# A change to a kernel

A Trainium2 kernel in raw Bass. Each change is traced through the code before it is run; then its result is given, and at the end why.

## The inputs

From the reference program:

~~~python
D_MODEL = 1024
BATCH = 1
SEQ = 512
DEPTH = 1
CHUNK = 64
Q_BLOCK = 128
MEM_LEN = 256
EPS = 1e-6
SSM_WIDTH = D_MODEL
SSM_GROUP = 16
SSM_GROUPS = SSM_WIDTH // SSM_GROUP
SSM_STATE = 64
DT_MIN = 1e-3
DT_MAX = 1e-1
DA_HEADS = 8
DA_HEAD_DIM = D_MODEL // (2 * DA_HEADS)
DA_V_DIM = 2 * DA_HEAD_DIM
DA_QK_WIDTH = DA_HEADS * 2 * DA_HEAD_DIM
DA_WIDTH = DA_HEADS * DA_V_DIM
ROPE_THETA = 10000.0
XA_HEADS = 4
XA_HEAD_DIM = D_MODEL // XA_HEADS
D_FF = 4 * D_MODEL
COL_SSM = SSM_WIDTH
COL_Q = COL_SSM + DA_QK_WIDTH
COL_K = COL_Q + DA_QK_WIDTH
COL_V = COL_K + DA_WIDTH
IN_COLS = COL_V + 2 * D_MODEL
F32 = jnp.float32
DEPTH_2 = 2
N_BRANCH = 4
BRANCH_WIDTH = D_MODEL // N_BRANCH
HEAD_DIM = 64
NSA_HEADS = BRANCH_WIDTH // HEAD_DIM
NSA_CMP_LEN = 32
NSA_CMP_STRIDE = 16
NSA_CMP_HIDDEN = 2 * HEAD_DIM
NSA_SEL_LEN = 64
NSA_N_SEL = 16
NSA_WINDOW = 512
NSA_FORCE_BONUS = 1.0e4
POOL_WINDOWS = (2, 4, 8, 16)
POOL_GROUP = BRANCH_WIDTH // len(POOL_WINDOWS)
CONV_WIDTH = 3
def setup_inputs(seed=0):
    out = dict(first_inputs(seed))
    for name, value in second_inputs(seed + 1).items():
        if name != "x":
            out[name + "_2"] = value
    return out
def setup_inputs(seed=0):
    import zlib
    import numpy as np
    out = dict(_drawn_inputs(seed))
    spreads = {}
    factors = {'b_gate': 8.0,
     'ssm_lambda_re': 64.0,
     'ssm_lambda_im': 26.776,
     'ssm_log_dt': 27.16,
     'ssm_b_re': 38.184,
     'ssm_b_im': 37.8,
     'ssm_c_re': 37.68,
     'ssm_c_im': 37.496,
     'b_glu': 8.0,
     'da_lambda_k2': 2.72,
     'fox_f_bias_2': 34.28,
     'cmp_pos_2': 7.67,
     'cmp_b1_2': 43.005,
     'cmp_b2_2': 25.975,
     'pool_scale_2': 2.956}
    for name, (base, spread) in spreads.items():
        noise = np.random.default_rng([zlib.crc32(name.encode()), seed]).standard_normal(out[name].shape)
        drawn = base * np.exp(spread * noise) if base else spread * noise
        out[name] = __import__('jax').numpy.asarray(drawn.astype(out[name].dtype))
    for name, factor in factors.items():
        out[name] = (out[name] * factor).astype(out[name].dtype)
    return out
~~~

## The kernel

This version passes the check below. Parts that the changes do not touch are left out, as marked.

~~~python
from contextlib import ExitStack
import numpy as np
import concourse.bass as bass
from concourse import mybir
F32 = mybir.dt.float32
F32R = mybir.dt.float32r
ALU = mybir.AluOpType
ACT = mybir.ActivationFunctionType
AX = mybir.AxisListType
P = 128
D = 1024
T = 512
KT = D // P
TT = T // P
MEM = 256
EPS = 1e-6
MASKED = -1e30
HEADS = 8
DH = 64
GROUPS, STATE, GW = 64, 64, 16
PAIRS = GROUPS // 2
PPB = 4
LO, HI = 16, 32
LAM_INIT = 0.8 - 0.6
XH = 4
XD = D // XH
LAYERS = 2
NH = 4
CMP_LEN, CMP_STRIDE = 32, 16
NC = (T - CMP_LEN) // CMP_STRIDE + 1
NBR = 4
Q_U, Q_HEAD, Q_GB = 0, 2, 10
Q_GLU, Q_DA, Q_SSM, Q_MIX = 12, 14, 16, 18
Q_KX, Q_VX, Q_XQ, Q_XO = 20, 22, 24, 26
Q_FF, Q_L2 = 28, 44
FF_ORDER = ((1, 0), (1, 1), (2, 0), (1, 2), (2, 1), (1, 3), (2, 2), (2, 3))
S_H0, S_YSG, S_YA, S_MEMN, S_YS2, S_MG, S_HX, S_OX, S_HF, S_L2 = (KT * i for i in range(10))
S_H, S_OBR, S_ACC, SL = (KT * i for i in range(4))
QL = 19
Q_END = Q_L2 + LAYERS * QL
V_MIX_PRE, V_BGATE, V_SSMD, V_BGLU, V_MIX_POST = 0, 8, 24, 32, 40
V_X_PRE, V_MEM, V_X_POST, V_FF_PRE, V_FF_POST = 48, 56, 64, 72, 80
V_HEADNORM, V_LQ1, V_LK1, V_LQ2, V_LK2, V_FINAL = 88, 89, 90, 91, 92, 93
V_LRE, V_LIM, V_LDT = 101, 133, 165
V_END = 197
L_NORM, L_POOL, L_CONV, L_FBIAS, L_B1, L_B2K = 0, 8, 10, 16, 17, 19
L_END = 20
C_ID, C_CAUSAL, C_CHUNK, C_SWAP = 0, 128, 256, 384
C_CMP = 512
C_VALID = 640
C_FQ, C_FK, C_NFK = 644, 645, 646
C_INV = 648
C_W = 680
C_END = 682
def build(nc, x_in, mem_in, weights, vecs, lvecs, consts, rope1, rope2, b_pad, c_pad,
          cmp_w1, cmp_pos, cmp_w2k, cmp_w2v, cmp_b2v, pool_w, out):
    ctx = ExitStack()
    with ctx:
        place = {"end": 16512}
        def sb(name, cols):
            place[name] = place["end"]
            place["end"] += -(-4 * cols // 32) * 32
            assert place["end"] <= 229344
            return nc.alloc_sbuf_tensor_at(name, [P, cols], F32, offset=place[name])
        def rounded(name, home, first, n, width=T):
            t = nc.alloc_sbuf_tensor_at(name, [P, n * width], F32R, offset=place[home] + 4 * T * first)
            return t[:, :].rearrange("p (k t) -> p k t", k=n, t=width)
        def sem(name):
            return ctx.enter_context(nc.semaphore(name))
        def sems(name, n):
            return [sem(f"{name}{i}") for i in range(n)]
        def blocks(ap, n, width=T):
            return ap.rearrange("p (k t) -> p k t", k=n, t=width)
        X = blocks(sb("residual", KT * T)[:, :], KT)
        H_ = sb("normed", KT * T)
        H = blocks(H_[:, :], KT)
        SLOTS = sb("weight_slots", 4 * KT * P)
        slot = [blocks(SLOTS[:, s * KT * P:(s + 1) * KT * P], KT, P) for s in range(4)]
        U_ = sb("u_region", KT * T)
        U = blocks(U_[:, :], KT)
        R = sb("wide_region", 32 * T)
        RB = blocks(R[:, :], 32)
        R3 = sb("work_region", 16 * T)
        WB = blocks(R3[:, :], 16)
        V_ = sb("v_region", KT * T)
        VB = blocks(V_[:, :], KT)
        TAB = sb("rope_tables", 2 * T)
        COS, SIN = TAB[:, 0:T], TAB[:, T:2 * T]
        EX = blocks(sb("attention_work", 11 * T)[:, :], 11)
        VEC = sb("vectors", V_END)
        LVEC = sb("layer_vectors", L_END)
        CON = sb("constants", C_END)
        SMALL = sb("small", 240)
# ... lines 94 to 96 left out
        HALF = SMALL[:, 20:52]
        HVAR, HR0, HRT, HRS = (SMALL[:, 52 + 32 * i:84 + 32 * i] for i in range(4))
        NMAX, RSUM, RINV = SMALL[:, 180:184], SMALL[:, 184:188], SMALL[:, 188:192]
        LAMP, LAME, NLAM, HN08 = SMALL[:, 192:194], SMALL[:, 194:196], SMALL[:, 196:197], SMALL[:, 197:198]
        ONE_ROW = SMALL[0:1, 200:232]
        bank = [ctx.enter_context(nc.psum_tensor(f"bank{i}", [P, T], F32)) for i in range(8)]
        TMP = [WB[:, i, :] for i in range(4)]
        ROT = [[WB[:, 6 + 2 * d + c, :] for c in range(2)] for d in range(2)]
        SS = [[WB[:, 10 + 2 * d + c, :] for c in range(2)] for d in range(2)]
        PTMP = [WB[:, 14 + c, :] for c in range(2)]
        S5C = R[:, 24 * T:32 * T]
        CT = S5C[:, 0:2048].rearrange("p (n c m) -> p n c m", n=PAIRS, c=2)
        BL = [S5C[:, 2048 + 256 * q:2304 + 256 * q].rearrange("p (c m) -> p c m", c=2) for q in range(PPB)]
        CL = [S5C[:, 3072 + 256 * q:3328 + 256 * q].rearrange("p (c m) -> p c m", c=2) for q in range(PPB)]
        LOT = V_[:, 0:1024].rearrange("p (n c i) -> p n c i", n=PAIRS, c=2)
        HIT = V_[:, 1024:3072].rearrange("p (n c j) -> p n c j", n=PAIRS, c=2)
        PREP = V_[:, 3072:4096].rearrange("p (a n) -> p a n", a=32)
        RADIUS = PREP[:, 0, :]
        def weight_parts(name, home, first):
            return [[rounded(f"{name}_{part}{i}", home, first + 4 * n + 2 * i, KT, P) for i in range(2)]
                    for n, part in enumerate(("hi", "lo"))]
        W_HEADS = weight_parts("head_weight", "wide_region", 8)
        W_MAIN = weight_parts("weight", "attention_work", 0)
        H1_HI, H1_LO = rounded("h1_hi", "normed", 0, 8), rounded("h1_lo", "residual", 0, 8)
        YSG_HI, YSG_LO = rounded("gelu_hi", "wide_region", 24, 8), rounded("gelu_lo", "work_region", 0, 8)
        YA_HI, YA_LO = rounded("ya_hi", "work_region", 8, 8), rounded("ya_lo", "wide_region", 16, 8)
        MEMN_HI, MEMN_LO = rounded("memn_hi", "normed", 0, KT, MEM), rounded("memn_lo", "normed", 4, KT, MEM)
        YS2_HI, YS2_LO = rounded("ys2_hi", "wide_region", 24, 8), rounded("ys2_lo", "u_region", 0, 8)
        MG_HI, MG_LO = rounded("mg_hi", "v_region", 0, 8), rounded("mg_lo", "work_region", 0, 8)
        HX_HI, HX_LO = rounded("hx_hi", "wide_region", 16, 8), rounded("hx_lo", "wide_region", 8, 8)
        OX_HI, OX_LO = rounded("ox_hi", "v_region", 0, 8), rounded("ox_lo", "normed", 0, 8)
        H_HI, H_LO = rounded("h_hi", "v_region", 0, 8), rounded("h_lo", "normed", 0, 8)
        F_HI = [rounded(f"ff_hi{i}", "wide_region", 16 * i + 8, 8) for i in range(2)]
        F_LO = [rounded(f"ff_lo{i}", "wide_region", 16 * i, 8) for i in range(2)]
        OBR_HI, OBR_LO = rounded("obr_hi", "work_region", 0, 8), rounded("obr_lo", "wide_region", 24, 8)
        ACC_HI, ACC_LO = rounded("acc_hi", "v_region", 0, 8), rounded("acc_lo", "u_region", 0, 8)
        QRAW, QSW, KRAW, KSW, QH, KH, VH = (EX[:, i, :] for i in range(7))
        PR = [EX[:, 7, :], EX[:, 8, :]]
        VT_H = WB[:, 5, :]
        PC = WB[:, 4, :]
        PTB = [EX[:, 9, :], EX[:, 10, :]]
        YA = RB[:, 16:24, :]
        YS2 = U
        PAIR = [EX[:, 8, :], EX[:, 9, :]]
        MG = WB[:, 0:8, :]
        SQ = WB[:, 8:16, :]
        MEMRAW, MEMN = blocks(V_[:, 2048:4096], KT, MEM), blocks(H_[:, 2048:4096], KT, MEM)
        MSQ = blocks(V_[:, 0:2048], KT, MEM)
        VT_X = [RB[:, 24, :], RB[:, 25, :]]
        KX, VX = blocks(U_[:, 0:2048], KT, MEM), blocks(U_[:, 2048:4096], 2, D)
        YB = RB[:, 0:8, :]
        HX, QX = RB[:, 8:16, :], RB[:, 24:32, :]
        YF = U
        RELU = [EX[:, 8 + i, :] for i in range(3)]
        APR, APT = [EX[:, 8, :], EX[:, 9, :]], [EX[:, 10, :], WB[:, 15, :]]
        NQ, KS, KW, VSW = WB[:, 0:2, :], WB[:, 2, :], WB[:, 3, :], WB[:, 4, :]
        VT = [RB[:, 6, :], RB[:, 7, :]]
        FQ, FK, FV = WB[:, 5:7, :], WB[:, 7:9, :], WB[:, 9:11, :]
        FCQ, FCK, KCVC = WB[:, 11, :], WB[:, 12, :], WB[:, 13, :]
        CW = R3[:, 14 * T:15 * T]
        G12 = CW[:, 0:64].rearrange("p (t g) -> p t g", t=TT)
        HID, KCR, KC, VC, KCT = CW[:, 64:128], CW[:, 128:128 + NC], CW[:, 160:160 + NC], CW[:, 192:256], CW[:, 256:320]
        RAW, RTMP = RB[:, 8:11, :], RB[:, 11:14, :]
        FZ, FL = RB[:, 14, :], RB[:, 15, :]
        FLAT = R[:, 16 * T:16 * T + CMP_LEN * NC].rearrange("p (l n) -> p l n", l=CMP_LEN)
        LW = R[:, 18 * T:20 * T]
        W2K, W2V, B2V, POS = LW[:, 0:128], LW[:, 128:192], LW[0:1, 192:256], LW[:, 256:288]
        PW = LW[:, 288:544].rearrange("p (b n) -> p b n", b=2)
        PA, PB = R[:, 20 * T:20 * T + 528], R[:, 20 * T + 528:20 * T + 1056]
        CP = R[:, 20 * T + 1056:20 * T + 1570]
        W1 = R[:, 24 * T:32 * T].rearrange("p (l n) -> p l n", l=CMP_LEN)
        PIN, CX, CB, CC = RB[:, 0:2, :], RB[:, 2:4, :], RB[:, 4:6, :], RB[:, 6:8, :]
        OBR = RB[:, 24:32, :]
        ACC = U
        ML = [RB[:, 4 * i:4 * i + 4, :] for i in range(6)] + [WB[:, 8 + 4 * i:12 + 4 * i, :] for i in range(2)]
        w_full, mm_done, evac_done = sems("w_full", 4), sems("mm_done", 4), sems("evac_done", 4)
        x_loaded, consts_in, mem_loaded, rope2_in, out_stored = (
            sem("x_loaded"), sem("consts_in"), sem("mem_loaded"), sem("rope2_in"), sem("out_stored"))
        x_again = sem("x_again")
        const_ready = sem("const_ready")
        hv_ready, hv_turned, v_turned, v_used, g_turned = (
            sem("hv_ready"), sem("hv_turned"), sem("v_turned"), sem("v_used"), sem("g_turned"))
        w_hi, w_lo = sems("w_hi", 4), sems("w_lo", 4)
        t_ready, hi_ready, lo_ready = sem("t_ready"), sem("hi_ready"), sem("lo_ready")
        sq_ready, ms_ready, var_ready = sem("sq_ready"), sem("ms_ready"), sem("var_ready")
        rstd_ready, bc_ready, bc_used = sem("rstd_ready"), sem("bc_ready"), sem("bc_used")
        x_ready = sem("x_ready")
        cl_zero, prep_dt, prep_exp, prep_arg, prep_sin, prep_done = (
            sem("cl_zero"), sem("prep_dt"), sem("prep_exp"), sem("prep_arg"), sem("prep_sin"), sem("prep_done"))
        ct_in = sem("ct_in")
        bl_full = sems("bl_full", PPB)
        bu_ready, bu_used, tab_ready, ss_ready = sem("bu_ready"), sem("bu_used"), sem("tab_ready"), sem("ss_ready")
        cl_ready, y_done, y_used = sem("cl_ready"), sem("y_done"), sem("y_used")
        lam_prod, lam_sum, lam_exp = sem("lam_prod"), sem("lam_sum"), sem("lam_exp")
        rope_done, da_scores, da_max, da_exp = sem("rope_done"), sem("da_scores"), sem("da_max"), sem("da_exp")
        da_probs, da_turned, da_copied, da_pv, da_out = (
            sem("da_probs"), sem("da_turned"), sem("da_copied"), sem("da_pv"), sem("da_out"))
# ... lines 194 to 211 left out
        def bank_free(pe, quad, s):
            if s >= 2:
                pe.wait_ge(evac_done[s - 2], quad + 1)
            elif not (isinstance(quad, int) and quad == 0):
                pe.wait_ge(evac_done[s + 2], quad)
        def gemm(pe, quad, s, hi, lo, width=T, stage=None, part=range(KT), parts=W_MAIN):
            if part[0] == 0:
                pe.wait_ge(w_lo[s], quad + 1)
# ... lines 220 to 228 left out
            if part[-1] == KT - 1:
                mm.then_inc(mm_done[s], 1)
        def turn_values(pe, quad, s, n, src, to, tiles=TT):
            pe.wait_ge(evac_done[s], quad + 1)
            for t in range(tiles):
                mm = pe.transpose(to[:, t * P:(t + 1) * P], src[:, t * P:(t + 1) * P], ident)
            mm.then_inc(v_turned, 1)
        def both(pe, quad, hi, lo, stage, width=T, norm=None):
            for i in range(2):
                for s in range(4):
                    gemm(pe, quad + i, s, hi, lo, width, stage if i == 0 and s == 0 else None)
                    if norm is not None and 4 * i + s:
                        norm_sum_block(pe, norm, 4 * i + s - 1)
            if norm is not None:
                norm_sum_block(pe, norm, KT - 1)
        def weight_hi(act, quad, s, parts=W_MAIN):
            act.wait_ge(w_full[s], 16 * quad + 16)
            if s >= 2:
                act.wait_ge(mm_done[s - 2], quad + 1)
            elif not (isinstance(quad, int) and quad == 0):
                act.wait_ge(mm_done[s + 2], quad)
            act.activation(parts[0][s % 2], slot[s], ACT.Copy).then_inc(w_hi[s], 1)
        def weight_lo(eng, quad, s, parts=W_MAIN):
            eng.wait_ge(w_hi[s], quad + 1)
            eng.tensor_tensor(parts[1][s % 2], slot[s], parts[0][s % 2].bitcast(F32),
                              ALU.subtract).then_inc(w_lo[s], 1)
        def ahead(act, quad, s, parts=W_MAIN):
            if s < 2:
                weight_hi(act, quad, s + 2, parts)
            else:
                weight_hi(act, quad + 1, s - 2, parts)
        def round_hi(act, stage, k, hi, t):
            act.wait_ge(t_ready, stage + (k + 1))
            act.activation(hi, t, ACT.Copy).then_inc(hi_ready, 1)
        def rest_lo(dve, stage, k, lo, t, hi):
            dve.wait_ge(hi_ready, stage + (k + 1))
            dve.tensor_tensor(lo, t, hi.bitcast(F32), ALU.subtract).then_inc(lo_ready, 1)
        def squares(act, src, width=T, to=SQ):
            for k in range(KT):
                act.activation(to[:, k, 0:width], src[:, k, 0:width], ACT.Square).then_inc(sq_ready, 1)
        def squares_of_sum(act, adds):
            for k in range(KT):
                act.wait_ge(x_ready, KT * (adds - 1) + (k + 1))
                act.activation(SQ[:, k, :], X[:, k, :], ACT.Square).then_inc(sq_ready, 1)
        def norm_sum_block(pe, n, k, tiles=TT, squared=SQ):
            if k == 0 and not (isinstance(n, int) and n == 0):
                pe.wait_ge(var_ready, n)
            pe.wait_ge(sq_ready, n * KT + (k + 1))
            for t in range(tiles):
                mm = pe.matmul(bank[6][:, t * KT + k:t * KT + k + 1], squared[:, k, t * P:(t + 1) * P], ones,
                               start=True, stop=True)
            if k == KT - 1:
                mm.then_inc(ms_ready, 1)
        def norm_sums(pe, n, tiles=TT, squared=SQ):
            for k in range(KT):
                norm_sum_block(pe, n, k, tiles, squared)
        def norm_mean(dve, n, tiles=TT):
            dve.wait_ge(ms_ready, n + 1)
            if not (isinstance(n, int) and n == 0):
                dve.wait_ge(rstd_ready, n)
            dve.tensor_reduce(VAR[:, 0:tiles], bank[6][:, 0:tiles * KT].rearrange("p (t k) -> p t k", t=tiles),
                              AX.X, ALU.add)
            dve.drain()
            dve.tensor_scalar(VAR[:, 0:tiles], VAR[:, 0:tiles], 1.0 / D, EPS, ALU.mult,
                              ALU.add).then_inc(var_ready, 1)
        def root(pool, v, r0, rt, rs):
            pool.tensor_tensor(r0, v, HALF[:, 0:v.shape[-1]], ALU.pow)
            pool.drain()
            pool.tensor_tensor(rt, r0, r0, ALU.mult)
            pool.drain()
            pool.tensor_tensor(rt, rt, v, ALU.mult)
            pool.drain()
            pool.tensor_scalar(rt, rt, -0.5, 1.5, ALU.mult, ALU.add)
            pool.drain()
            return pool.tensor_tensor(rs, rt, r0, ALU.mult)
        def norm_root(pool, n, tiles=TT):
            pool.wait_ge(var_ready, n + 1)
            if not (isinstance(n, int) and n == 0):
                pool.wait_ge(bc_ready, n)
            root(pool, VAR[:, 0:tiles], R0[:, 0:tiles], RT[:, 0:tiles],
                 RSTD[:, 0:tiles]).then_inc(rstd_ready, 1)
        def norm_spread(pe, n, tiles=TT):
            pe.wait_ge(rstd_ready, n + 1)
            if not (isinstance(n, int) and n == 0):
                pe.wait_ge(bc_used, n)
            for t in range(tiles):
                mm = pe.matmul(bank[7][:, t * P:(t + 1) * P],
                               RSTD[:, t:t + 1].to_broadcast([P, P]), ident, start=True, stop=True)
            mm.then_inc(bc_ready, 1)
        def norm_apply(dve, n, dst, src, gain, width=T):
            dve.wait_ge(bc_ready, n + 1)
            for k in range(KT):
                op = dve.scalar_tensor_tensor(dst[:, k, 0:width], src[:, k, 0:width], gain[:, k:k + 1],
                                              bank[7][:, 0:width], ALU.mult, ALU.mult)
            op.then_inc(bc_used, 1)
            return op
        def norm_split(dve, n, stage, t, hi, lo, src, gain, width=T):
            dve.wait_ge(bc_ready, n + 1)
            for k in range(KT + 2):
                if k < KT:
                    dve.scalar_tensor_tensor(t[:, k, 0:width], src[:, k, 0:width], gain[:, k:k + 1],
                                             bank[7][:, 0:width], ALU.mult, ALU.mult).then_inc(t_ready, 1)
                if k >= 2:
                    rest_lo(dve, stage, k - 2, lo[:, k - 2, :], t[:, k - 2, :], hi[:, k - 2, :])
            dve.sem_inc(bc_used, 1)
        def residual_add(dve, n, y, gain):
            dve.wait_ge(bc_ready, n + 1)
            for k in range(KT + 1):
                if k < KT:
                    op = dve.scalar_tensor_tensor(y[:, k, :], y[:, k, :], gain[:, k:k + 1], bank[7][:, :],
                                                  ALU.mult, ALU.mult)
                if k == KT - 1:
                    op.then_inc(bc_used, 1)
                if k:
                    dve.tensor_tensor(X[:, k - 1, :], X[:, k - 1, :], y[:, k - 1, :], ALU.add).then_inc(x_ready, 1)
                dve.drain()
        def copy_out(act, quad, s, dst, scale=1.0):
            act.wait_ge(mm_done[s], quad + 1)
            act.activation(dst, bank[s % 2][:, 0:dst.shape[-1]], ACT.Copy, scale=scale).then_inc(evac_done[s], 1)
        def one(ap, i):
            if isinstance(i, int):
                return ap[:, i, :]
            return ap[:, bass.ds(i, 1), :].rearrange("p a t -> p (a t)")
        def column(i):
            return VEC[:, i:i + 1] if isinstance(i, int) else VEC[:, bass.ds(i, 1)]
        def vec(col, n=KT):
            return VEC[:, col:col + n]
        def heads(eng, body):
            with eng.Fori(0, HEADS - 1) as b:
                body(b, False)
            body(HEADS - 1, True)
        STEPS = [(h, j, kind) for h in range(NH) for j in range(TT) for kind in ("cmp", "slc", "win", "fox")]
        NS = len(STEPS)
        FILL = 32
        def filler(i):
            if i >= NS:
                return []
            return [divmod(h, 2) for h in range(2 * i * FILL // NS, 2 * (i + 1) * FILL // NS)]
        block = ctx.enter_context(nc.Block())
        @block.sync
        def _(sp):
            for s in range(4):
                sp.dma_start(slot[s], weights[s]).then_inc(w_full[s], 16)
            with sp.Fori(1, Q_END) as quad:
                for s in range(4):
                    src = sp.snap(quad * 4 + s)
                    need = sp.snap(quad + 0)
                    sp.wait_ge(w_lo[s], need)
                    sp.dma_start(slot[s], weights[bass.ds(src, 1)].rearrange("a p k n -> (a p) k n")).then_inc(w_full[s], 16)
            sp.wait_ge(bc_used, 10)
            sp.dma_start(out, H).then_inc(out_stored, 16)
            sp.wait_ge(out_stored, 16)
        @block.tensor
        def _(pe):
            pe.wait_ge(const_ready, 1)
            norm_sums(pe, 0)
            pe.wait_ge(lam_prod, 1)
            for c in range(2):
                mm = pe.matmul(bank[5][:, c:c + 1], LAMP[:, c:c + 1].to_broadcast([P, P]), ones, start=True, stop=True)
            mm.then_inc(lam_sum, 1)
            norm_spread(pe, 0)
            for quad in range(Q_U, Q_HEAD + 1):
                for s in range(4):
                    gemm(pe, quad, s, H1_HI, H1_LO, T, S_H0 if quad == 0 and s == 0 else None, parts=W_HEADS)
            def head_values(hd, src=VT_H):
                pe.wait_ge(hv_ready, hd + 1)
                for t in range(TT):
                    mm = pe.transpose(bank[1][:, t * P:(t + 1) * P], src[:, t * P:(t + 1) * P], ident)
                mm.then_inc(hv_turned, 1)
# ... lines 398 to 401 left out
            def da_score(b, j, c):
                m = 8 * b + 2 * j + c
                if j == 0 and c == 0:
                    pe.wait_ge(rope_done, b + 1)
                pe.wait_ge(da_exp, m + 1)
                rows = slice(DH * c, DH * c + DH)
                pe.matmul(bank[5][:, 0:(j + 1) * P], QH[rows, j * P:(j + 1) * P], KH[rows, 0:(j + 1) * P],
                          start=True, stop=False)
                pe.matmul(bank[5][:, j * P:(j + 1) * P], ident, CON[:, C_CHUNK:C_CHUNK + P],
                          start=False, stop=True).then_inc(da_scores, 1)
            def da_turn(b, j):
                pe.wait_ge(da_probs, 4 * b + j + 1)
                pe.wait_ge(da_copied, 4 * b + j + 1)
                for t in range(j + 1):
                    mm = pe.transpose(bank[6][:, t * P:(t + 1) * P], PC[:, t * P:(t + 1) * P], ident)
                mm.then_inc(da_turned, 1)
            def da_values(b, j):
                if j == 0:
                    pe.wait_ge(da_out, b + 1)
                    pe.wait_ge(evac_done[3], b + (Q_HEAD + 1))
                pe.wait_ge(da_copied, 4 * b + j + 2)
                for t in range(j + 1):
                    mm = pe.matmul(bank[7][:, j * P:(j + 1) * P], VH[:, t * P:(t + 1) * P],
                                   PTB[j % 2][:, t * P:(t + 1) * P], start=(t == 0), stop=(t == j))
                mm.then_inc(da_pv, 1)
            def s5_in(b, q):
                pe.wait_ge(bl_full[q], 16 * b + 16)
                pe.wait_ge(bu_used, 4 * b + q + 1)
                for c in range(2):
                    mm = pe.matmul(bank[2 + c][:, :], BL[q][:, c, :], one(U, b), start=True, stop=True)
                mm.then_inc(bu_ready, 1)
            def s5_out(b, q):
                pe.wait_ge(ss_ready, 4 * b + q + 3)
                pe.wait_ge(cl_ready, 4 * b + q + 1)
                if q == 0:
                    pe.wait_ge(y_used, b + 1)
                for c in range(2):
                    mm = pe.matmul(bank[4][:, :], CL[q][:, c, :], SS[q % 2][c], start=(q == 0 and c == 0),
                                   stop=(q == PPB - 1 and c == 1))
                mm.then_inc(y_done, 1)
# ... lines 442 to 515 left out
            def xa_score(i):
                h, j = divmod(i, TT)
                if i >= 2:
                    pe.wait_ge(xa_exp, i - 1)
                for k in range(2):
                    mm = pe.matmul(bank[2 + i % 2][:, 0:MEM], QX[:, 2 * h + k, j * P:(j + 1) * P],
                                   KX[:, 2 * h + k, :], start=(k == 0), stop=(k == 1))
                mm.then_inc(xa_scores, 1)
            def xa_turn(i):
                pe.wait_ge(xa_probs, i + 1)
                if i >= 2:
                    pe.wait_ge(xa_copied, i - 1)
                for k in range(2):
                    mm = pe.transpose(bank[4 + i % 2][:, k * P:(k + 1) * P], APR[i % 2][:, k * P:(k + 1) * P], ident)
                mm.then_inc(xa_turned, 1)
            def xa_values(i):
                h, j = divmod(i, TT)
                if j == 0 and h >= 1:
                    pe.wait_ge(lo_ready, S_OX + 2 * h)
                pe.wait_ge(xa_copied, i + 1)
                for e in range(2):
                    for k in range(2):
                        mm = pe.matmul(bank[6 + e][:, j * P:(j + 1) * P],
                                       VX[:, k, h * XD + e * P:h * XD + (e + 1) * P],
                                       APT[i % 2][:, k * P:(k + 1) * P], start=(k == 0), stop=(k == 1))
                mm.then_inc(xa_pv, 1)
# ... lines 542 to 651 left out
                def turn(i):
                    h, j, kind = STEPS[i]
                    pe.wait_ge(at_probs, L * NS + (i + 1))
                    pe.wait_ge(at_copied, L * NS + (i + 1))
                    to = bank[4 + i % 2]
                    if kind == "cmp":
                        mm = pe.transpose(to[0:NC, 0:P], APR[i % 2][:, 0:NC], ident)
                    else:
                        for t in range(j + 1):
                            mm = pe.transpose(to[:, t * P:(t + 1) * P], APR[i % 2][:, t * P:(t + 1) * P], ident)
                    mm.then_inc(at_turned, 1)
# ... lines 663 to 704 left out
                            pe.matmul(to, w_h[:, k, :], OBR_HI[:, k, :], start=(k == 2 * i), stop=False)
                            pe.matmul(to, w_h[:, k, :], OBR_LO[:, k, :], start=False, stop=False)
                            mm = pe.matmul(to, w_l[:, k, :], OBR_HI[:, k, :], start=False,
                                           stop=(k == 2 * i + 1))
                    mm.then_inc(mm_done[s], 1)
                both(pe, q0 + 17, ACC_HI, ACC_LO, SL * L + (S_L2 + S_ACC), norm=L + 8)
            norm_spread(pe, 9)
        @block.scalar
        def _(act):
            act.dma_start(X, x_in).then_inc(x_loaded, 16)
            act.dma_start(VEC[:, :], vecs).then_inc(consts_in, 16)
            act.dma_start(CON[:, :], consts).then_inc(consts_in, 16)
            act.dma_start(TAB[:, :], rope1).then_inc(consts_in, 16)
            act.sem_inc(da_exp, 1)
            act.sem_inc(da_copied, 1)
            act.sem_inc(da_out, 1)
            act.sem_inc(at_exp, 2)
            act.sem_inc(at_copied, 2)
            act.sem_inc(at_out, 2)
            act.wait_ge(x_loaded, 16)
            squares(act, X)
            weight_hi(act, Q_U, 0, W_HEADS)
            weight_hi(act, Q_U, 1, W_HEADS)
            act.wait_ge(consts_in, 48)
            act.activation(PREP[:, 1, :], vec(V_LDT, PAIRS), ACT.Exp).then_inc(prep_dt, 1)
            act.wait_ge(lam_sum, 1)
            act.activation(LAME, bank[5][:, 0:2], ACT.Exp).then_inc(lam_exp, 1)
            for k in range(KT):
                round_hi(act, S_H0, k, H1_HI[:, k, :], X[:, k, :])
            for blk in range(KT):
# ... lines 735 to 742 left out
            def gate_b(blk):
                s = blk % 4
                act.wait_ge(mm_done[s], Q_GB + blk // 4 + 1)
                act.activation(RB[:, 8 + blk, :], bank[s % 2][:, :], ACT.Identity,
                               bias=column(V_BGATE + 8 + blk)).then_inc(evac_done[s], 1)
            def head_evac(hd, s):
                if s < 3:
# ... lines 750 to 761 left out
                elif s == 2:
                    act.activation(one(RB, hd), bank[0][:, :], ACT.Identity,
                                   bias=column(hd + V_BGATE)).then_inc(evac_done[s], 1)
                else:
                    act.wait_ge(hv_turned, hd + 1)
                    act.activation(VH, bank[1][:, :], ACT.Copy).then_inc(evac_done[s], 1)
            def head_values(hd, dst=VT_H):
                ahead(act, hd + Q_HEAD, 3, W_HEADS)
                act.wait_ge(mm_done[3], hd + (Q_HEAD + 1))
                act.activation(dst, bank[1][:, :], ACT.Copy).then_inc(hv_ready, 1)
            for s in range(4):
                if s == 3:
# ... lines 774 to 777 left out
            def da_exponent(b, j, c):
                act.wait_ge(da_max, 8 * b + 2 * j + c + 1)
                at = 2 * (j % 2) + c
                act.activation(PR[c][:, 0:(j + 1) * P], bank[5][:, 0:(j + 1) * P], ACT.Exp,
                               bias=NMAX[:, at:at + 1], accum_out=RSUM[:, at:at + 1]).then_inc(da_exp, 1)
            def da_copy(b, j):
                act.wait_ge(da_turned, 4 * b + j + 2)
                act.wait_ge(da_pv, 4 * b + j + 1)
                act.activation(PTB[j % 2][:, 0:(j + 1) * P], bank[6][:, 0:(j + 1) * P], ACT.Copy).then_inc(da_copied, 1)
# ... lines 787 to 826 left out
            gate_b(3)
            act.wait_ge(mem_loaded, 16)
            squares(act, MEMRAW, MEM, MSQ)
            for blk in range(4, KT):
# ... lines 831 to 833 left out
            for blk in range(KT):
# ... lines 835 to 845 left out
                act.activation(PAIR[blk % 2], bank[s % 2][:, :], ACT.Sigmoid,
                               bias=column(V_BGLU + blk)).then_inc(evac_done[s], 1)
                if blk >= 4:
                    act.activation(R[:, 4 * s * T:4 * (s + 1) * T], R[:, 4 * s * T:4 * (s + 1) * T],
# ... lines 850 to 854 left out
            for blk in range(KT + 1):
                if blk < KT:
                    ahead(act, Q_SSM + blk // 4, blk % 4)
                if blk:
                    round_hi(act, S_MG, blk - 1, MG_HI[:, blk - 1, :], MG[:, blk - 1, :])
            def store_values(n, src, dst):
                act.wait_ge(v_turned, n + 1)
                act.activation(dst, src, ACT.Copy).then_inc(v_used, 1)
            def store_and_square(quad, s, blk):
                ahead(act, quad, s)
                act.wait_ge(mm_done[s], quad + 1)
                act.activation(SQ[:, blk, :], bank[s % 2][:, :], ACT.Square).then_inc(sq_ready, 1)
                act.activation(YB[:, blk, :], bank[s % 2][:, :], ACT.Copy).then_inc(evac_done[s], 1)
            for blk in range(KT):
# ... lines 869 to 888 left out
            def xa_exponent(i):
                act.wait_ge(xa_max, i + 1)
                if i >= 2:
                    act.wait_ge(xa_turned, i - 1)
                at = i % 2
                act.activation(APR[at][:, 0:MEM], bank[2 + at][:, 0:MEM], ACT.Exp, bias=NMAX[:, at:at + 1],
                               accum_out=RSUM[:, at:at + 1]).then_inc(xa_exp, 1)
            def xa_copy(i):
                act.wait_ge(xa_turned, i + 1)
                if i >= 2:
                    act.wait_ge(xa_pv, i - 1)
                act.activation(APT[i % 2][:, 0:MEM], bank[4 + i % 2][:, 0:MEM], ACT.Copy).then_inc(xa_copied, 1)
            def xa_round(h):
                act.wait_ge(xa_pv, TT * (h + 1))
                for e in range(2):
                    act.activation(OX_HI[:, 2 * h + e, :], bank[6 + e][:, :], ACT.Copy).then_inc(hi_ready, 1)
# ... lines 905 to 918 left out
            def ff_block(c, quad, i, s):
                ahead(act, quad, s)
                act.wait_ge(ff_lo, 4 * i + (KT * c + s + 1))
                act.wait_ge(mm_done[s], quad + 1)
                act.activation(RELU[s % 2], bank[s % 2][:, :], ACT.Relu).then_inc(evac_done[s], 1)
                act.drain()
                act.activation(one(F_HI[c % 2], 4 * i + s), RELU[s % 2], ACT.Square).then_inc(ff_hi, 1)
            for step, (which, c) in enumerate(FF_ORDER[:-1]):
                with act.Fori(0, 2) as i:
# ... lines 928 to 933 left out
            for blk in range(KT):
# ... lines 935 to 937 left out
                act.wait_ge(evac_done[s], quad + 1)
                act.activation(SQ[:, blk, :], YF[:, blk, :], ACT.Square).then_inc(sq_ready, 1)
            act.wait_ge(ms_ready, 7)
            squares_of_sum(act, 3)
            with act.Fori(0, LAYERS) as L:
# ... lines 943 to 947 left out
                for k in range(KT):
                    round_hi(act, stages + S_H, k, H_HI[:, k, :], H[:, k, :])
                def store(quad, s, dst, scale=1.0):
                    ahead(act, quad, s)
                    copy_out(act, quad, s, dst, scale)
# ... lines 953 to 998 left out
                def exponent(i):
                    h, j, kind = STEPS[i]
                    width = NC if kind == "cmp" else (j + 1) * P
                    act.wait_ge(at_max, L * NS + (i + 1))
                    act.wait_ge(at_turned, L * NS + (i + 1))
                    at = i % 2
                    act.activation(APR[at][:, 0:width], bank[2 + at][:, 0:width], ACT.Exp, bias=NMAX[:, at:at + 1],
                                   accum_out=RSUM[:, at:at + 1]).then_inc(at_exp, 1)
                def turned_copy(i):
                    h, j, kind = STEPS[i]
                    act.wait_ge(at_turned, L * NS + (i + 3))
                    act.wait_ge(at_pv, L * NS + (i + 1))
                    if kind == "cmp":
                        act.activation(APT[i % 2][0:NC, 0:P], bank[4 + i % 2][0:NC, 0:P], ACT.Copy).then_inc(at_copied, 1)
                    else:
                        width = (j + 1) * P
                        act.activation(APT[i % 2][:, 0:width], bank[4 + i % 2][:, 0:width], ACT.Copy).then_inc(at_copied, 1)
                def head_out(h):
                    rows = slice(64 * (h % 2), 64 * (h % 2) + 64)
                    act.wait_ge(at_pv, L * NS + (16 * (h + 1) + 2))
                    act.activation(OBR[rows, h // 2, :], bank[6][rows, :], ACT.Copy).then_inc(at_out, 1)
                    act.activation(OBR[rows, 6 + h // 2, :], bank[7][rows, :], ACT.Copy).then_inc(at_out, 1)
# ... lines 1021 to 1051 left out
                for blk in range(KT):
# ... lines 1053 to 1055 left out
                    act.wait_ge(evac_done[s], quad + 1)
                    act.activation(SQ[:, blk, :], X[:, blk, :], ACT.Square).then_inc(sq_ready, 1)
        @block.vector
        def _(dve):
# ... lines 1060 to 1066 left out
            dve.sem_inc(ff_lo, 2)
            dve.wait_ge(consts_in, 48)
            dve.sem_inc(const_ready, 1)
            norm_mean(dve, 0)
            dve.tensor_tensor(LAMP[:, 0:1], vec(V_LQ1, 1), vec(V_LK1, 1), ALU.mult)
            dve.tensor_tensor(LAMP[:, 1:2], vec(V_LQ2, 1), vec(V_LK2, 1), ALU.mult).then_inc(lam_prod, 1)
            dve.tensor_scalar(HN08, vec(V_HEADNORM, 1), 1.0 - LAM_INIT, None, ALU.mult)
            norm_split(dve, 0, S_H0, X, H1_HI, H1_LO, X, vec(V_MIX_PRE))
# ... lines 1075 to 1078 left out
            DT, RE, ARG, ARGC, SN, CS = (PREP[:, i, :] for i in range(1, 7))
            A, B, C, E, F, G, I, J = (PREP[:, i, :] for i in range(8, 16))
            lre, lim = vec(V_LRE, PAIRS), vec(V_LIM, PAIRS)
            def seq(*ops):
                for op in ops:
                    op()
                dve.drain()
            def tt(o, a, b, op):
                return lambda: dve.tensor_tensor(o, a, b, op)
            def ts(o, a, x, y, op0, op1=None):
                if op1 is None:
                    return lambda: dve.tensor_scalar(o, a, x, None, op0)
                return lambda: dve.tensor_scalar(o, a, x, y, op0, op1)
            def stt(o, a, x, b, op0, op1):
                return lambda: dve.scalar_tensor_tensor(o, a, x, b, op0, op1)
# ... lines 1094 to 1141 left out
            def da_row_max(b, j, c):
                dve.wait_ge(da_scores, 8 * b + 2 * j + c + 1)
                at = 2 * (j % 2) + c
                dve.tensor_reduce(NMAX[:, at:at + 1], bank[5][:, 0:(j + 1) * P], AX.X, ALU.max,
                                  negate=True).then_inc(da_max, 1)
            def da_combine(b, j):
                dve.wait_ge(da_exp, 8 * b + 2 * j + 3)
                o, w = 2 * (j % 2), (j + 1) * P
                dve.reciprocal(RINV[:, 0:2], RSUM[:, o:o + 2])
                dve.drain()
                dve.tensor_scalar(PR[0][:, 0:w], PR[0][:, 0:w], RINV[:, 0:1], None, ALU.mult)
                dve.tensor_scalar(PR[1][:, 0:w], PR[1][:, 0:w], RINV[:, 1:2], NLAM, ALU.mult, ALU.mult)
                dve.drain()
                dve.wait_ge(da_turned, 4 * b + j + 1)
                dve.tensor_tensor(PC[:, 0:w], PR[0][:, 0:w], PR[1][:, 0:w], ALU.add).then_inc(da_probs, 1)
            def s5_scan(b, q):
                n = 4 * b + q
                cs, sn = ROT[q % 2]
                rad = PREP[:, 0, n:n + 1] if isinstance(b, int) else PREP[:, 0, bass.ds(n, 1)]
                dve.wait_ge(tab_ready, n + 1)
                dve.wait_ge(bu_ready, n + 1)
                dve.tensor_tensor(TMP[0], bank[2][:, :], cs, ALU.mult)
                dve.tensor_tensor(TMP[1], bank[3][:, :], sn, ALU.mult)
                dve.tensor_tensor(TMP[2], bank[3][:, :], cs, ALU.mult)
                dve.tensor_tensor(TMP[3], bank[2][:, :], sn, ALU.mult).then_inc(bu_used, 1)
                dve.drain()
                dve.tensor_tensor(TMP[0], TMP[0], TMP[1], ALU.add)
                dve.tensor_tensor(TMP[2], TMP[2], TMP[3], ALU.subtract)
                dve.drain()
                dve.tensor_tensor_scan(TMP[1], rad.to_broadcast([P, T]), TMP[0], 0.0, ALU.mult, ALU.add)
                dve.tensor_tensor_scan(TMP[3], rad.to_broadcast([P, T]), TMP[2], 0.0, ALU.mult, ALU.add)
                dve.drain()
            def s5_turn_back(b, q):
                n = 4 * b + q
                cs, sn = ROT[q % 2]
                re, im = SS[q % 2]
                dve.wait_ge(y_done, n + 3)
                dve.tensor_tensor(re, TMP[1], cs, ALU.mult)
                dve.tensor_tensor(TMP[0], TMP[3], sn, ALU.mult)
                dve.tensor_tensor(im, TMP[3], cs, ALU.mult)
                dve.tensor_tensor(TMP[2], TMP[1], sn, ALU.mult)
                dve.drain()
                dve.tensor_tensor(re, re, TMP[0], ALU.subtract)
                dve.tensor_tensor(im, im, TMP[2], ALU.add).then_inc(ss_ready, 1)
            def head_body(b, last):
                for q in range(PPB):
                    da_row_max(b, q, 0)
                    s5_scan(b, q)
                    da_row_max(b, q, 1)
                    s5_turn_back(b, q)
                    if not last and q < 2:
                        weight_lo(dve, b + (Q_HEAD + 1), q + 2, W_HEADS)
                    da_combine(b, q)
                dve.wait_ge(y_done, 4 * b + 8)
                dve.scalar_tensor_tensor(one(U, b), one(U, b), column(b + V_SSMD), bank[4][:, :],
                                         ALU.mult, ALU.add).then_inc(y_used, 1)
# ... lines 1198 to 1206 left out
            def glu(blk):
                s = blk % 4
                dve.wait_ge(evac_done[s], Q_GLU + blk // 4 + 1)
                dve.tensor_tensor(U[:, blk, :], PAIR[blk % 2], U[:, blk, :], ALU.mult).then_inc(ys_ready, 1)
# ... lines 1211 to 1240 left out
            norm_mean(dve, 2)
            dve.wait_ge(x_again, 16)
            for s in range(4):
                dve.wait_ge(evac_done[s], Q_MIX + 2)
# ... lines 1245 to 1247 left out
            def xa_rest(h):
                for e in range(2):
                    rest_lo(dve, S_OX, 2 * h + e, OX_LO[:, 2 * h + e, :], bank[6 + e][:, :], OX_HI[:, 2 * h + e, :])
# ... lines 1251 to 1294 left out
            with dve.Fori(0, LAYERS) as L:
# ... lines 1296 to 1311 left out
                dve.wait_ge(sw_ready, L + 1)
                dve.wait_ge(rope2_in, 16)
                for i in range(3):
                    dve.tensor_tensor(RTMP[:, i, :], RAW[:, i, :], COS, ALU.mult)
# ... lines 1316 to 1438 left out
                        rest_lo(dve, stages + S_ACC, ob - 1, ACC_LO[:, ob - 1, :], ACC[:, ob - 1, :], ACC_HI[:, ob - 1, :])
                for blk in range(KT):
                    s = blk % 4
                    dve.wait_ge(mm_done[s], q0 + (18 + blk // 4))
                    op = dve.tensor_tensor(X[:, blk, :], X[:, blk, :], bank[s % 2][:, :], ALU.add)
                    op.then_inc(evac_done[s], 1)
                dve.drain()
                dve.sem_inc(x_ready, KT)
            norm_mean(dve, 9)
            norm_apply(dve, 9, H, X, vec(V_FINAL))
        @block.gpsimd
        def _(pool):
            pool.dma_start(CT, c_pad).then_inc(ct_in, 16)
            for q in range(PPB):
                pool.dma_start(BL[q], b_pad[q]).then_inc(bl_full[q], 16)
            for q in range(PPB):
                op = pool.memset(CL[q], 0.0)
            pool.drain()
            pool.sem_inc(cl_zero, 1)
# ... lines 1458 to 1472 left out
                def part(tab, c):
                    if isinstance(b, int):
                        return tab[:, n, c, :]
                    return tab[:, bass.ds(n, 1), c, :].rearrange("p a i -> p (a i)")
# ... lines 1477 to 1488 left out
            def rope_products(hd):
                for s in range(2):
                    pool.wait_ge(evac_done[s], hd + (Q_HEAD + 1))
                for raw, swapped in ((QRAW, QSW), (KRAW, KSW)):
                    pool.tensor_tensor(raw, raw, COS, ALU.mult)
                    pool.tensor_tensor(swapped, swapped, SIN, ALU.mult)
            def rope_sums(hd):
                pool.drain()
                if not isinstance(hd, int):
                    pool.wait_ge(da_scores, 8 * hd)
                pool.tensor_tensor(QH, QRAW, QSW, ALU.add)
                pool.tensor_tensor(KH, KRAW, KSW, ALU.add).then_inc(rope_done, 1)
            def next_input(b, q):
                pool.wait_ge(bu_ready, 4 * b + q + 1)
                src = b_pad[4 * b + q + 4] if isinstance(b, int) else \
                    b_pad[bass.ds(4 * b + q + 4, 1)].rearrange("a p c m -> (a p) c m")
                pool.dma_start(BL[q], src).then_inc(bl_full[q], 16)
            def head_body(b, last):
                table(b, 1)
# ... lines 1508 to 1528 left out
            pool.wait_ge(ss_ready, PAIRS + 2)
            pool.dma_start(MEMRAW, mem_in).then_inc(mem_loaded, 16)
            pool.wait_ge(da_scores, 8 * HEADS)
            pool.dma_start(TAB[:, :], rope2).then_inc(rope2_in, 16)
            pool.wait_ge(da_pv, 4 * HEADS + 2)
            weight_lo(pool, Q_GB, 2)
# ... lines 1535 to 1544 left out
            for s in range(4):
                pool.wait_ge(mm_done[s], Q_GLU)
            pool.dma_start(X, x_in).then_inc(x_again, 16)
            weight_lo(pool, Q_GLU, 2)
            weight_lo(pool, Q_GLU, 3)
            def weights_lo(first, last):
                with pool.Fori(first, last) as quad:
                    for s in range(4):
                        weight_lo(pool, quad, s)
            def root_within(quad, *norms):
                for s in range(2):
                    weight_lo(pool, quad, s)
                for n in norms:
                    norm_root(pool, n)
                for s in (2, 3):
                    weight_lo(pool, quad, s)
# ... lines 1561 to 1568 left out
            with pool.Fori(0, LAYERS) as L:
# ... lines 1570 to 1572 left out
                def layer(ap):
                    return ap[bass.ds(L, 1)].rearrange("a p n -> (a p) n")
                pool.wait_ge(x_ready, L * KT + 3 * KT)
                pool.dma_start(LVEC[:, :], layer(lvecs)).then_inc(lvec_in, 16)
                for dst, src in ((W2K, cmp_w2k), (W2V, cmp_w2v), (B2V, cmp_b2v), (POS, cmp_pos), (LW[:, 288:544], pool_w)):
                    pool.dma_start(dst, layer(src)).then_inc(lw_in, 16)
                pool.dma_start(R[:, 24 * T:32 * T], layer(cmp_w1)).then_inc(w1_in, 16)
                norm_root(pool, L + 7)
# ... lines 1581 to 1587 left out
def tables():
    f = np.float32
    def angles(theta, half, dim):
        inv = (f(theta) ** (-np.arange(half, dtype=f) * f(2.0) / f(dim))).astype(f)
        return (np.arange(T, dtype=f)[None, :] * inv[:, None]).astype(f)
    a1 = angles(10000.0, DH // 2, DH)
    cos1, sin1 = np.cos(a1).astype(f), np.sin(a1).astype(f)
    rope1 = np.concatenate([np.tile(cos1, (4, 1)), np.concatenate([-sin1, sin1] * 2, 0)], 1)
# ... lines 1596 to 1599 left out
    rope2 = np.concatenate([np.tile(c, (2, 1)), np.tile(s, (2, 1))], 1)
# ... lines 1601 to 1624 left out
def stream(w):
    k, n = w.shape
    return w.reshape(k // P, P, n // P, P).transpose(2, 1, 0, 3)
def by_partition(v):
    return v.reshape(-1, P).T
def kernel(x, mem, norm_mix_pre, w_in, b_gate, ssm_lambda_re, ssm_lambda_im, ssm_log_dt,
# ... lines 1631 to 1719 left out
    args = {k: nc.dram_tensor(k, v.shape, mybir.dt.from_np(v.dtype), kind="ExternalInput").ap()
            for k, v in arrays.items()}
    out = nc.dram_tensor("out", (P, KT, T), F32, kind="ExternalOutput").ap()
# ... lines 1723 to 1727 left out
~~~

## The check

Each version is built for the chip and then run in the instruction-level simulator with its race detector on. The run must end, and the outputs must be finite and agree with the reference within bounds. A version can fail by a data race, a semaphore race, a deadlock, NaN or inf, wrong values, a read of memory that it has not written, or a refusal by the build. The simulator fills memory that was never written with NaN and refuses most reads of bytes that still belong to an earlier tile.

## Change 1, to the kernel above

~~~diff
--- before.py
+++ after.py
@@ -172,7 +172,7 @@
         w_full, mm_done, evac_done = sems("w_full", 4), sems("mm_done", 4), sems("evac_done", 4)
         x_loaded, consts_in, mem_loaded, rope2_in, out_stored = (
             sem("x_loaded"), sem("consts_in"), sem("mem_loaded"), sem("rope2_in"), sem("out_stored"))
-        x_again = sem("x_again")
+        x_again, x_odd, out_ready = sem("x_again"), sem("x_odd"), sem("out_ready")
         const_ready = sem("const_ready")
         hv_ready, hv_turned, v_turned, v_used, g_turned = (
             sem("hv_ready"), sem("hv_turned"), sem("v_turned"), sem("v_used"), sem("g_turned"))
@@ -315,13 +315,6 @@
                 mm = pe.matmul(bank[7][:, t * P:(t + 1) * P],
                                RSTD[:, t:t + 1].to_broadcast([P, P]), ident, start=True, stop=True)
             mm.then_inc(bc_ready, 1)
-        def norm_apply(dve, n, dst, src, gain, width=T):
-            dve.wait_ge(bc_ready, n + 1)
-            for k in range(KT):
-                op = dve.scalar_tensor_tensor(dst[:, k, 0:width], src[:, k, 0:width], gain[:, k:k + 1],
-                                              bank[7][:, 0:width], ALU.mult, ALU.mult)
-            op.then_inc(bc_used, 1)
-            return op
         def norm_split(dve, n, stage, t, hi, lo, src, gain, width=T):
             dve.wait_ge(bc_ready, n + 1)
             for k in range(KT + 2):
@@ -367,6 +360,8 @@
         block = ctx.enter_context(nc.Block())
         @block.sync
         def _(sp):
+            for k in range(1, KT, 2):
+                sp.dma_start(X[:, k, :], x_in[:, k, :]).then_inc(x_odd, 16)
             for s in range(4):
                 sp.dma_start(slot[s], weights[s]).then_inc(w_full[s], 16)
             with sp.Fori(1, Q_END) as quad:
@@ -375,9 +370,10 @@
                     need = sp.snap(quad + 0)
                     sp.wait_ge(w_lo[s], need)
                     sp.dma_start(slot[s], weights[bass.ds(src, 1)].rearrange("a p k n -> (a p) k n")).then_inc(w_full[s], 16)
-            sp.wait_ge(bc_used, 10)
-            sp.dma_start(out, H).then_inc(out_stored, 16)
-            sp.wait_ge(out_stored, 16)
+            for k in range(0, KT, 2):
+                sp.wait_ge(out_ready, k + 2)
+                sp.dma_start(out[:, k:k + 2, :], H[:, k:k + 2, :]).then_inc(out_stored, 16)
+            sp.wait_ge(out_stored, 16 * KT // 2)
         @block.tensor
         def _(pe):
             pe.wait_ge(const_ready, 1)
@@ -711,7 +707,8 @@
             norm_spread(pe, 9)
         @block.scalar
         def _(act):
-            act.dma_start(X, x_in).then_inc(x_loaded, 16)
+            for k in range(0, KT, 2):
+                act.dma_start(X[:, k, :], x_in[:, k, :]).then_inc(x_loaded, 16)
             act.dma_start(VEC[:, :], vecs).then_inc(consts_in, 16)
             act.dma_start(CON[:, :], consts).then_inc(consts_in, 16)
             act.dma_start(TAB[:, :], rope1).then_inc(consts_in, 16)
@@ -721,8 +718,9 @@
             act.sem_inc(at_exp, 2)
             act.sem_inc(at_copied, 2)
             act.sem_inc(at_out, 2)
-            act.wait_ge(x_loaded, 16)
-            squares(act, X)
+            for k in range(KT):
+                act.wait_ge((x_loaded, x_odd)[k % 2], 16 * (k // 2) + 16)
+                act.activation(SQ[:, k, :], X[:, k, :], ACT.Square).then_inc(sq_ready, 1)
             weight_hi(act, Q_U, 0, W_HEADS)
             weight_hi(act, Q_U, 1, W_HEADS)
             act.wait_ge(consts_in, 48)
@@ -1149,11 +1147,11 @@
                 o, w = 2 * (j % 2), (j + 1) * P
                 dve.reciprocal(RINV[:, 0:2], RSUM[:, o:o + 2])
                 dve.drain()
-                dve.tensor_scalar(PR[0][:, 0:w], PR[0][:, 0:w], RINV[:, 0:1], None, ALU.mult)
                 dve.tensor_scalar(PR[1][:, 0:w], PR[1][:, 0:w], RINV[:, 1:2], NLAM, ALU.mult, ALU.mult)
                 dve.drain()
                 dve.wait_ge(da_turned, 4 * b + j + 1)
-                dve.tensor_tensor(PC[:, 0:w], PR[0][:, 0:w], PR[1][:, 0:w], ALU.add).then_inc(da_probs, 1)
+                dve.scalar_tensor_tensor(PC[:, 0:w], PR[0][:, 0:w], RINV[:, 0:1], PR[1][:, 0:w],
+                                         ALU.mult, ALU.add).then_inc(da_probs, 1)
             def s5_scan(b, q):
                 n = 4 * b + q
                 cs, sn = ROT[q % 2]
@@ -1445,7 +1443,10 @@
                 dve.drain()
                 dve.sem_inc(x_ready, KT)
             norm_mean(dve, 9)
-            norm_apply(dve, 9, H, X, vec(V_FINAL))
+            dve.wait_ge(bc_ready, 10)
+            for k in range(KT):
+                dve.scalar_tensor_tensor(H[:, k, :], X[:, k, :], column(V_FINAL + k), bank[7][:, :],
+                                         ALU.mult, ALU.mult).then_inc(out_ready, 1)
         @block.gpsimd
         def _(pool):
             pool.dma_start(CT, c_pad).then_inc(ct_in, 16)
~~~

### Trace

1. The hunks, in order.
   - Semaphores: `x_odd` and `out_ready` are added beside `x_again`.
   - `norm_apply` is deleted.
   - SP head: four DMAs fill X blocks 1, 3, 5, 7, each `.then_inc(x_odd, 16)`, ahead of the weight slots.
   - SP tail: the wait `bc_used, 10` and the single store become four two-block stores of `H`, gated by `out_ready`, with a last wait of `16 * KT // 2`.
   - ACT head: one X load becomes four, for blocks 0, 2, 4, 6, each `.then_inc(x_loaded, 16)`.
   - ACT squares: the full wait and `squares(act, X)` become a wait per block on `x_loaded` or `x_odd`, then a Square into `SQ[:, k, :]`.
   - `da_combine`: the scaling of `PR[0]` is folded into a `scalar_tensor_tensor` that writes `PC`.
   - Final norm: eight DVE operations write `H`, each incrementing `out_ready`.

2. Semaphores and the deletion. Three names are created in one statement, replacing one; the visible new uses match these names. The total number of semaphores cannot be formed, since part of the declarations is left out (194 to 211), but two more is small. The only printed call of `norm_apply` was the last one, which the diff replaces. Nothing printed is left calling it.

3. `da_combine`, first trip, b = 0, j = 0: o = 0, w = 128. `dve.reciprocal(RINV[:, 0:2], ...)` is followed by `dve.drain()`, so both scalars have landed. `PR[1]` is scaled in place, then drained. The new operation reads `PR[0]` raw, `RINV[:, 0:1]` and the scaled `PR[1]`, giving PR0*r0 + PR1*r1*NLAM, the same value as before. At j = 3, o = 2 and w = 512, within a block. Both tensor inputs are SBUF starting at partition 0, and the scalar is [P, 1] fp32, so the operands are legal.

4. Can ACT overwrite `PR[0]` before the later read? The next writer is `da_exponent(b, j+1, 0)`, which waits `da_max`. That increment comes from `da_row_max`, issued on DVE behind this operation. The Trainium skill describes the Vector queue as strict FIFO and says the next operation does not start until the pipe empties, save the unheld case. The removed operation had read `PR[0]` at that same last place, so the last read has not moved. `RINV` is next written by the following `reciprocal`, with drains from `s5_scan` between. `PC` still waits `da_turned` 4b + j + 1. The hunk closes.

5. Final norm. `norm_spread(pe, 9)` raises `bc_ready` to 10 after its last matmul into `bank[7]`, and DVE waits for 10 before reading. `column(V_FINAL + k)` with an int k gives `VEC[:, 101-8+k]`, that is columns 93 to 100, the same as `vec(V_FINAL)[:, k:k+1]`. `X` is behind the layers' `dve.drain()`. The last `bc_used` increment is gone; its only printed waiter at value 10 was the removed SP line, since `norm_spread` with n = 9 needs only 9, so no printed waiter starves.

6. Stores. `out_ready` counts 1 to 8 from one engine, each increment attached to its producing operation. SP at k = 0 waits 2 and stores blocks 0, 1; k = 2 waits 4; k = 6 waits 8 and stores 6, 7. DVE completes in queue order, so value k + 2 means blocks up to k + 1 are written. Four stores give 64, and `16 * KT // 2` = 64 is the full total. That shared semaphore is read only at its total, so the mixing of increments there is harmless.

7. The loads by the ACT queue. Four DMAs are issued with no wait between them, all adding 16 to `x_loaded`. The squares loop runs:
   - k = 0: `x_loaded` >= 16, then read `X[:, 0, :]`.
   - k = 2: `x_loaded` >= 32, read block 2.
   - k = 4: `x_loaded` >= 48.
   - k = 6: `x_loaded` >= 64, the total.
   
   Does 16 mean the block 0 load has landed? The Trainium skill's page on DMA says a DMA spreads over up to 16 engines that finish independently, each adding 1, and that a wait for 16·(k+1) can pass before DMA k lands when the next DMA on the same semaphore is in flight. Block 0 might have 10 engine increments and block 2 six: the count is 16 and the wait passes with six shares of block 0 missing. No line between the four `act.dma_start` calls stops this, since the first wait stands after all four are issued.

8. Could sharing one queue save it? Each DMA of a [128, 512] block has 128 partitions, so k = 16 engines; each engine's ring is ordered, but nothing orders one engine against another. The same skill page says completion is not FIFO per issuing engine and asks for one semaphore per in-flight slot. So the queue does not close the suspicion.

9. The odd blocks. `x_odd` gets 16 from each of four SP loads, also with no wait between. Waits at k = 1, 3, 5, 7 need 16, 32, 48, 64. Only k = 7 needs the total. The same fault therefore stands at 16, 32 and 48 of `x_odd`. In contrast, `consts_in` receives three loads but its printed waits are for 48, the whole, and each `w_full[s]` slot is reloaded only after `w_lo[s]` shows the earlier load consumed.

10. Later readers of X. After the loop ACT has seen 64 on both counts, so everything has landed before `round_hi`. DVE's `norm_split` reads X behind `bc_ready`, which follows `ms_ready`, which needs all eight `sq_ready`, the eighth after the `x_odd` total. A DVE wait on `x_loaded` in the lines left out (1060 to 1066) cannot be judged. `x_again` reloads X much later behind `mm_done`.

11. Deadlock check. All four loads on each queue are issued without a wait, so both totals reach 64. The weights follow on SP unconditionally. Nothing starves.

12. Ranking. The arithmetic of `da_combine`, the final norm and the stores hold. The first fault is in the opening squares: waits at 16, 32 and 48 on `x_loaded` and `x_odd` can be met by increments of different in-flight DMAs. The consequence on an unlucky schedule would be a read of a half-landed X block, but the wait itself is ambiguous on every schedule, so a semaphore race is the forecast, with a data race on `X` as the near alternative.

Verdict before the run: it fails with a semaphore race (chance of passing: 10 in 100).

### Result

The version failed with a semaphore race.

~~~text
SemaphoreRace: Activation (I-7561) waits for semaphore $112 x_loaded >= 16, which can be met by Activation (I-7547) (incremented it to 16) and also by Activation (I-7550) (incremented it to 64): on hardware the wait may pass after either.
~~~

## Trying a fix

Steps 7 and 9 found this fault. The message names ACT's wait for `x_loaded` >= 16: four unwaited loads share that count, so I-7547 and I-7550, which brings it to 64, can each satisfy it. `x_odd` has the same slip. Each in-flight block load needs its own semaphore.

~~~diff
--- before.py
+++ after.py
@@ -174,4 +174,5 @@
             sem("x_loaded"), sem("consts_in"), sem("mem_loaded"), sem("rope2_in"), sem("out_stored"))
         x_again, x_odd, out_ready = sem("x_again"), sem("x_odd"), sem("out_ready")
+        x_part = [x_loaded, x_odd] + sems("x_part", KT - 2)
         const_ready = sem("const_ready")
         hv_ready, hv_turned, v_turned, v_used, g_turned = (
@@ -362,5 +363,5 @@
         def _(sp):
             for k in range(1, KT, 2):
-                sp.dma_start(X[:, k, :], x_in[:, k, :]).then_inc(x_odd, 16)
+                sp.dma_start(X[:, k, :], x_in[:, k, :]).then_inc(x_part[k], 16)
             for s in range(4):
                 sp.dma_start(slot[s], weights[s]).then_inc(w_full[s], 16)
@@ -709,5 +710,5 @@
         def _(act):
             for k in range(0, KT, 2):
-                act.dma_start(X[:, k, :], x_in[:, k, :]).then_inc(x_loaded, 16)
+                act.dma_start(X[:, k, :], x_in[:, k, :]).then_inc(x_part[k], 16)
             act.dma_start(VEC[:, :], vecs).then_inc(consts_in, 16)
             act.dma_start(CON[:, :], consts).then_inc(consts_in, 16)
@@ -720,5 +721,5 @@
             act.sem_inc(at_out, 2)
             for k in range(KT):
-                act.wait_ge((x_loaded, x_odd)[k % 2], 16 * (k // 2) + 16)
+                act.wait_ge(x_part[k], 16)
                 act.activation(SQ[:, k, :], X[:, k, :], ACT.Square).then_inc(sq_ready, 1)
             weight_hi(act, Q_U, 0, W_HEADS)
~~~

Each of the eight semaphores receives one load's 16 and is waited at 16, its total, so no other load can meet the wait. Blocks 0 and 1 keep `x_loaded` and `x_odd`, so a left-out wait for 16 on the former would still end. Six more semaphores should fit, although the declarations are partly hidden. The remaining risk is a later fault in the final stores or in `da_combine`, whose printed order looks sound. Chance of passing: 88 in 100.

The patched version passed the check.

The pass confirms that the patched lines remove the ambiguous waits on both `x_loaded` and `x_odd`; the patched version was not run on a chip. The patch cures the fault: each of the eight loads has its own count. No load waits on another, so it keeps the overlap and the whole change, at the price of six semaphores. The printed waits on `consts_in` and `out_stored` use the full total, so they need no mending.

## Why change 1 failed

The rule is in the Trainium skill's page on DMA: a DMA runs on up to 16 engines that finish independently, so a later DMA's early completions can fill an earlier one's count.

Before the change these lines were protected because one DMA filled all of X and ACT waited for its full 16.

A chip can be harmed: the skill page reports partitions still stale after such a wait on trn2. Here `Square` could read a half-landed block; that harm is not run.

The trace in hindsight. The forecast was right. Step 7 decided it, and step 8 rightly refused the shared queue as an order. Step 9's contrast with `consts_in` and `w_full[s]` holds on recount.

The first run settles the `x_loaded` wait at 16. It leaves `x_odd`, step 9's second fault, not run by itself; in the patched version that semaphore counts block 1 alone. Steps 2 and 10 left open the semaphore total and a DVE wait in left-out lines. The pass shows that the total, with six more, was accepted by the build, and that no left-out wait on `x_loaded` kept the run from ending.

To carry over. When one load is split into several DMAs that share a semaphore and are issued without waits between them, check every wait below the full total: such a count does not say which DMA has landed. Either wait for the full total, or give each chunk that is read before the total its own semaphore.
